# A change to a kernel

A Trainium2 kernel in raw Bass. Each change is traced through the code before it is run; then its result is given, and at the end why.

## The inputs

From the reference program:

~~~python
D_MODEL = 1024
BATCH = 1
SEQ = 128
DEPTH = 2
DEC_BATCH = 1
DEC_SEQ = 512
PAST_LEN = 256
GRID_W = 64
D_MIX = D_MODEL
N_DIFF_HEADS = 4
DIFF_HEAD_DIM = 64
DIFF_V_DIM = 2 * DIFF_HEAD_DIM
D_DIFF_QK = N_DIFF_HEADS * 2 * DIFF_HEAD_DIM
D_DIFF = N_DIFF_HEADS * DIFF_V_DIM
N_MLA_HEADS = 4
MLA_NOPE_DIM = 64
MLA_ROPE_DIM = 32
MLA_V_DIM = 128
Q_LORA = 256
KV_LORA = 128
D_MLA = N_MLA_HEADS * MLA_V_DIM
D_IN_PROJ = 2 * D_DIFF_QK + D_DIFF + Q_LORA + KV_LORA + MLA_ROPE_DIM
D_FF = 2816
N_EXPERTS = 8
TOP_K = 2
D_FF_EXPERT = 1408
N_DENSE = (DEPTH + 1) // 2
N_MOE = DEPTH // 2
ROPE_THETA = 10000.0
RMS_EPS = 1e-6
Q_BLOCK = 128
kernel_name = "hymba_diffmla_diffusion_step"
~~~

The reference program's inputs, by name, type and shape:

~~~text
x_prompt: float32 [1, 128, 1024]
x_sample: float32 [1, 512, 1024]
cache_diff_k: float32 [1, 2, 256, 4, 128]
cache_diff_v: float32 [1, 2, 256, 4, 128]
cache_mla_ckv: float32 [1, 2, 256, 128]
cache_mla_krope: float32 [1, 2, 256, 32]
c: float32 [1, 1024]
c_ctx: float32 [1024]
w_ada: float32 [2, 1024, 6144]
b_ada: float32 [2, 6144]
norm_mix_g: float32 [2, 1024]
norm_ffn_g: float32 [2, 1024]
w_in: float32 [2, 1024, 1952]
mla_q_norm_g: float32 [2, 256]
mla_kv_norm_g: float32 [2, 128]
w_uq: float32 [2, 256, 384]
w_uk: float32 [2, 128, 256]
w_uv: float32 [2, 128, 512]
diff_lq1: float32 [2, 64]
diff_lk1: float32 [2, 64]
diff_lq2: float32 [2, 64]
diff_lk2: float32 [2, 64]
diff_subln_g: float32 [2, 128]
w_o: float32 [2, 1024, 1024]
w_gate: float32 [1, 1024, 2816]
w_up: float32 [1, 1024, 2816]
w_down: float32 [1, 2816, 1024]
router: float32 [1, 1024, 8]
moe_w_gate: float32 [1, 8, 1024, 1408]
moe_w_up: float32 [1, 8, 1024, 1408]
moe_w_down: float32 [1, 8, 1408, 1024]
final_norm_g: float32 [1024]
~~~

## The kernel

This version passes the check below. Parts that the changes do not touch are left out, as marked.

~~~python
import math
from contextlib import ExitStack
import numpy as np
import concourse.bass as bass
from concourse import mybir
P = 128
D_MODEL, KC = 1024, 8
N_LAT, N_PROMPT = 512, 128
T = N_LAT + N_PROMPT
TX = T + 2
TT = T // P
PAST = 256
NKEY = PAST + T
KT = NKEY // P
LAT_KEYS = PAST + N_LAT
DEPTH = 2
HEADS, HD = 4, 64
QL, KVL, ROPE, NOPE = 256, 128, 32, 64
MQK = NOPE + ROPE
D_FF, FC = 2816, 22
NE, D_FFE, FCE = 8, 1408, 11
SLOTS = 17
GRID_W, THETA, EPS = 64, 10000.0, 1e-6
D_SCALE, M_SCALE = HD ** -0.5, MQK ** -0.5
ITEMS = HEADS * TT
N_ITEMS = HEADS * (TT - 1) + 1
def items_before(l, f):
    return (2 * l + f) * N_ITEMS
V_BADA, V_MIX, V_FFN, V_FIN, V_QN, V_KVN, V_SUB = 0, 96, 112, 128, 136, 140, 142
NV = 144
RING, RING_F = 3, 2048
SUBS_KEPT, SUB_F = 2, 1024
TH = T // 2
GAINS_EARLY = 5
FF_HALF = (range(0, 12), range(12, FC))
MRING, PIECE_F = 9, 2048
# ... lines 37 to 48 left out
EPIECES = expert_pieces()
NPC = len(EPIECES)
# ... lines 51 to 83 left out
def rows_at(j):
    return rows_until_down(KC, 0) if j == len(FF_HALF[0]) else rows_until(j)
# ... lines 86 to 114 left out
def plan():
    main, aux = {}, {}
    main_freed, aux_freed = [], []
    def m(label, sem, val):
        main[label] = len(main_freed)
        main_freed.append((sem, val))
    def left_out():
        main[("left out", len(main_freed))] = len(main_freed)
        main_freed.append(main_freed[-3])
    def x(label, sem, val):
        aux[label] = len(aux_freed)
        aux_freed.append((sem, val))
# ... lines 127 to 130 left out
    for l in range(DEPTH):
# ... lines 132 to 168 left out
        if l == 0:
            x(("norm", l, "ffn"), "var_ready", 4 * l + 4)
            for half, js in enumerate(FF_HALF):
# ... lines 172 to 174 left out
                for d in range(KC):
                    m(("down", half, d), "x_upd", 8 + 8 * half + d + 1)
        else:
            x(("logits",), "logits_out", 1)
            m(("token_sq",), "var_ready", 4 * l + 4)
# ... lines 180 to 193 stand in the diff
MAIN, AUX, MAIN_FREED, AUX_FREED = plan()
NO_PRODUCT = {n for label, n in MAIN.items() if label[0] in ("left out", "prompt_scores", "ada0", "kr")}
NOT_COUNTED = {n for label, n in AUX.items() if label[0] in ("ada0", "logits") or label[-1] in ("ckv", "cq")}
def products(label):
    n = MAIN[label]
    return 1 + next(k for k in range(n) if n - 1 - k not in NO_PRODUCT)
# ... lines 200 to 202 left out
def sub_pieces():
    subs, labels = [], []
    n_first = 0
    def add(label, piece, ks, cs, group, sem="main_done"):
        labels.append(label)
        value = {"main_done": MAIN, "aux_done": AUX}[sem][group] + 1 if sem != "down_first" else group
# ... lines 209 to 217 left out
        for half in range(2):
# ... lines 219 to 238 left out
def sub_slots():
    slots, last, latest, shared = [], [], {}, 0
# ... lines 241 to 266 left out
def build(nc, d):
    f32, i32, u32 = mybir.dt.float32, mybir.dt.int32, mybir.dt.uint32
# ... lines 269 to 275 stand in the diff
    w_ada = d["w_ada"].rearrange("l (k p) n -> l p k n", p=P)
    w_in = d["w_in"].rearrange("l (k p) n -> l p k n", p=P)
# ... lines 278 to 285 left out
    with ctx:
        def sb(name, shape, dt=f32):
            return ctx.enter_context(nc.sbuf_tensor(name, shape, dt))
        sems = {}
        def sem(name):
            sems[name] = ctx.enter_context(nc.semaphore(name))
            return sems[name]
        x_t = sb("x_t", [P, KC, T])
# ... lines 294 to 305 left out
        ident, ones, before = sb("ident", [P, P]), sb("ones", [P, P]), sb("before", [P, P])
# ... lines 307 to 316 left out
        silu = sb("silu", [P, 2, KC])
        prompt_tok = sb("prompt_tok", [P, HEADS, P])
        ada_rows_t = sq[:, :, 0:512]
        router_w = sb("router_w", [P, KC, NE])
        lg = sb("lg", [P, TT, NE])
        rt = sb("rt", [P, 8, TT, NE])
# ... lines 323 to 333 stand in the diff
        AR = ATT + 2 * 512 + RING * RING_F + SMALL_W + KC * TX + 2 * SUBS_KEPT * SUB_F
        HT = KC * TX
        zone_at = (nc.sbuf_base + 31) // 32 * 32
        zone = sb("zone", [P, HT + AR])
        h_t = zone[:, 0:HT].rearrange("p (k n) -> p k n", k=KC)[:, :, 0:T]
        arena = zone[:, HT:HT + AR]
        at = [0]
# ... lines 341 to 366 left out
        in_cos = nc.alloc_sbuf_tensor_at("in_cos", [P, RING_F], f32, offset=early_place)
# ... lines 368 to 392 left out
        HJ = len(FF_HALF[0])
# ... lines 394 to 398 left out
        spare = arena[:, h_split_at + (HJ - KC) * T:h_split_at + KC * TX]
# ... lines 400 to 405 left out
        at[0] = 0
        def zcut(n, pat=None, **kw):
            a = zone[:, at[0]:at[0] + n]
            at[0] += n
            return a.rearrange(pat, **kw) if pat else a
        def zsplit(name, shape, dt=f32r):
            n = int(np.prod(shape[1:]))
            a = nc.alloc_sbuf_tensor_at(name, shape, dt, offset=zone_at + 4 * at[0])
            at[0] += n
            return a
        mraw_f32 = zone[:, 0:MRING * PIECE_F]
        mraw = zsplit("mraw", [P, MRING, PIECE_F], f32)
        xg_at, small_at, tok_at = MRING * PIECE_F, HT + ATT + 1024 + RING * RING_F, HT + h_split_at
# ... lines 419 to 421 left out
        htok = zone[:, tok_at:tok_at + TT * D_MODEL].rearrange("p (t n) -> p t n", t=TT)
        assert xg_at + HT <= HT + ATT + 1024 and small_at + 2 * D_MODEL <= tok_at
        assert tok_at + TT * D_MODEL <= HT + sub_at
        onehot = rb[:].rearrange("p (t n) -> p t n", t=TT)
# ... lines 426 to 451 stand in the diff
        def pair(n):
# ... lines 453 to 461 left out
        const_in, small_in, vec_in, cond_gates = sem("const_in"), sem("small_in"), sem("vec_in"), sem("cond_gates")
# ... lines 463 to 466 left out
        layer_w_in, cache_k_in, cache_v_in, cache_c_in = ([sem(f"{n}{l}") for l in range(DEPTH)] for n in
                                                          ("layer_w_in", "cache_k_in", "cache_v_in", "cache_c_in"))
        kr_copied, kr_summed, kr_done, uq_out = (sem(n) for n in ("kr_copied", "kr_summed", "kr_done", "uq_out"))
        main_done, aux_done = sem("main_done"), sem("aux_done")
# ... lines 471 to 475 left out
        sq_ready, sq_used, acc_ready = sem("sq_ready"), sem("sq_used"), sem("acc_ready")
        var_ready, std_ready, xn_ready, h_ready = sem("var_ready"), sem("std_ready"), sem("xn_ready"), sem("h_ready")
        head_sq, hvar_ready, hstd_ready, tok_normed = (sem(n) for n in ("head_sq", "hvar_ready", "hstd_ready", "tok_normed"))
        lora_ready, raw_ready, rot_used, rope_done = (sem(n) for n in ("lora_ready", "raw_ready", "rot_used", "rope_done"))
# ... lines 480 to 485 left out
        x_upd = sem("x_upd")
# ... lines 487 to 493 left out
        htok_scaled, htok_ready = sem("htok_scaled"), sem("htok_ready")
        no_tokens, tokens_out, tokens_in, rows_out = (sem(n) for n in ("no_tokens", "tokens_out", "tokens_in", "rows_out"))
# ... lines 496 to 501 left out
        m_arrived = [sem(f"m_arrived{i}") for i in range(MRING)]
        w_hi_ready, w_split, pc_done = sem("w_hi_ready"), sem("w_split"), sem("pc_done")
        xs_in, esilu_ready, eact_ready = sem("xs_in"), sem("esilu_ready"), sem("eact_ready")
# ... lines 505 to 517 stand in the diff
        def turn_bank(c):
# ... lines 519 to 521 left out
        def pieces_done(s, n):
            return SPLITS + NPC * s + n + 1
# ... lines 524 to 578 left out
        def _(sp):
# ... lines 580 to 626 left out
            def expert_piece(e, n):
# ... lines 628 to 633 left out
                sp.dma_start(dst, src).then_inc(m_arrived[n % MRING], 16)
            sp.wait_ge(mod_rows, 2 * len(MODS))
            for c in range(2):
                sp.dma_start(gate_rows[c].rearrange("(k p) -> p k", p=P), mod[:, 1, 40:48, c], allow_slow_non_contiguous=True).then_inc(cond_gates, 16)
# ... lines 638 to 640 left out
            sp.wait_ge(pv_evac, items_before(DEPTH, 0))
# ... lines 642 to 651 stand in the diff
            for n in range(FREE_EARLY):
                expert_piece(0, n)
            for t in range(TT):
                sp.wait_ge(htok_ready, t + 1)
                sp.dma_start(token_rows[t * P:(t + 1) * P, :], htok[:, t, :]).then_inc(rows_out, 16)
            sp.wait_ge(slots_ready, 1)
            with sp.Fori(0, SLOTS - 1) as s:
                e = expert(s)
                for n in range(MRING, NPC):
                    sp.wait_ge(w_split, NPC * s + n + 1 - MRING)
                    expert_piece(e, n)
                e = expert(s + 1)
                for n in range(MRING):
                    sp.wait_ge(w_split, NPC * s + n + 1 + NPC - MRING)
                    expert_piece(e, n)
            e = expert(SLOTS - 1)
            for n in range(MRING, NPC):
                sp.wait_ge(w_split, NPC * (SLOTS - 1) + n + 1 - MRING)
                expert_piece(e, n)
            sp.wait_ge(w_split, NPC * (SLOTS - 1) + MRING + FIN_SLOT + 1)
# ... lines 672 to 682 stand in the diff
        def _(pool):
            steps_done = [0]
            def link(ins):
                steps_done[0] += 1
                ins.then_inc(pool_step, 1)
                pool.wait_ge(pool_step, steps_done[0])
# ... lines 689 to 701 left out
            def rope_item(l, r):
# ... lines 703 to 709 left out
                nc.gpsimd.tensor_tensor(out[:, 0:N_LAT], out[:, 0:N_LAT], rtmp[:, n % 2, :], ALU.add).then_inc(rope_done, 1)
            for l in range(DEPTH):
# ... lines 712 to 727 left out
                for h in range(HEADS):
# ... lines 729 to 773 stand in the diff
                pool.wait_ge(xs_in, 16 * (s + 1))
# ... lines 775 to 800 stand in the diff
            act.wait_ge(cond_zero, 1)
# ... lines 802 to 806 left out
            def square(l, kind, k, src, view=lambda a: a):
# ... lines 808 to 810 left out
                nc.scalar.activation(view(sq[:, n % 2, :]), src, ACT.Square).then_inc(sq_ready, 1)
# ... lines 812 to 820 left out
            def modulate(n, l, which, split=True, ks=range(KC)):
                for k in ks:
                    act.wait_ge(xn_ready, 8 * n + k + 1)
                    s0 = 0 if which == 0 else 24
                    for c, (a, b) in enumerate(((0, N_LAT), (N_LAT, T))):
                        ins = nc.scalar.activation(h_t[:, k, a:b], h_t[:, k, a:b], ACT.Identity,
                                                   bias=mod[:, l, s0 + k, c:c + 1],
                                                   scale=gain[:, l, which, k, c:c + 1])
# ... lines 829 to 852 left out
            for l in range(DEPTH):
# ... lines 854 to 931 left out
                def attention(f, between, ahead=lambda i: None):
# ... lines 933 to 952 left out
                    def values_out(i):
# ... lines 954 to 967 left out
                        for n, h in enumerate(heads):
                            ins = nc.scalar.activation(m_out(qt)[:, h, :], ps[:, o + P * n:o + P * n + P], ACT.Copy,
                                                       scale=stat[:, HEADS * qt + h, 4:5])
                        ins.then_inc(pv_evac, 1)
                    def squares(i):
                        qt, heads, _ = item(f, i)
                        act.wait_ge(pv_evac, base + i + 1)
                        for h in heads:
                            ins = nc.scalar.activation(sq[:, i % 2, P * h:P * h + P], d_tok[:, qt, h, :], ACT.Square,
                                                       accum_out=stat[:, HEADS * qt + h, 6:7])
# ... lines 978 to 1022 left out
                def turned_hi(f, tt, n):
                    act.wait_ge(o_turned, N_TURN * l + n + 1)
                    nc.scalar.activation(h_hi[:, 4 * f:4 * f + 4, tt * P:(tt + 1) * P],
                                         ps[:, O_AT:O_AT + 512].rearrange("p (h n) -> p h n", h=4), ACT.Copy,
                                         scale=subg[:, l:l + 1] if f == 0 else 1.0).then_inc(o_hi, 1)
# ... lines 1028 to 1068 left out
                if l == 0:
                    for half, js in enumerate(FF_HALF):
# ... lines 1071 to 1088 left out
                        for d_ in range(KC):
# ... lines 1090 to 1092 left out
                            if half:
# ... lines 1094 to 1100 left out
                                if d_ == 0:
                                    nc.scalar.activation(f_hi[:, :, T:TX], mod[:, 1, 0:8, :], ACT.Copy).then_inc(shift_hi, 1)
            act.wait_ge(groups_done, 4 * DEPTH + 4)
            nc.scalar.activation(logits_t[:, 0:TH], ps[:, 3072:3072 + TH], ACT.Copy)
            nc.scalar.activation(logits_t[:, TH:TX], ps[:, 3584:3584 + TX - TH], ACT.Copy).then_inc(logits_out, 1)
# ... lines 1106 to 1109 left out
            for t in range(TT):
                act.wait_ge(main_done, MAIN[("htok", t)] + 1)
                o = 1024 * (MAIN[("htok", t)] % 3)
                nc.scalar.activation(htok[:, t, :], ps[:, o:o + 1024], ACT.Copy, scale=token_rstd[:, t:t + 1]).then_inc(htok_scaled, 1)
# ... lines 1114 to 1133 stand in the diff
                                     ACT.Copy).then_inc(ehi_ready, 1)
            def piece_hi(s, n):
                act.wait_ge(*expert_arrival(s, n))
                act.wait_ge(pc_done, NPC * s + n + 1)
                a = slice(0, piece_size(n % NPC))
                nc.scalar.activation(w_hi[:, n % SPLITS, a], mraw[:, n % MRING, a], ACT.Copy).then_inc(w_hi_ready, 1)
            def expert_hi(s, last):
# ... lines 1141 to 1144 left out
                def silu(c):
                    act.wait_ge(pc_done, pieces_done(s, EPIECE_AT["gate", c, 4]))
# ... lines 1147 to 1150 left out
                def turned(c):
# ... lines 1152 to 1155 left out
                    else:
                        dst, kn = ea_hi[:, BLK[c][0]:BLK[c][1], :], BLK[c][1] - BLK[c][0]
                        act.wait_ge(pc_done, pieces_done(s, -1))
# ... lines 1159 to 1162 left out
                turned(0)
                silu(1)
# ... lines 1165 to 1177 stand in the diff
                turned("xa")
# ... lines 1179 to 1215 stand in the diff
        @block.vector
        def _(dve):
            steps_done = [0]
            def link(ins):
                steps_done[0] += 1
                ins.then_inc(dve_step, 1)
                dve.wait_ge(dve_step, steps_done[0])
# ... lines 1223 to 1234 left out
            def make_gain(l, which, k0=0, k1=KC):
                at = (V_MIX, V_FFN)[which] + 8 * l
# ... lines 1237 to 1332 left out
            def key_rope(l):
                rows = slice(NOPE, MQK)
# ... lines 1335 to 1351 left out
            def query_sum(l):
                dve.wait_ge(rot_used, 9 * l + 9)
                for h in range(HEADS):
                    rows = slice(ROPE * h, ROPE * h + ROPE)
# ... lines 1356 to 1669 left out
            nc.vector.tensor_scalar(token_rstd, ps[:, o:o + T].rearrange("p (t n) -> p t n", n=P)[:, :, 0], 1.0 / D_MODEL, EPS, ALU.mult, ALU.add).then_inc(var_ready, 1)
# ... lines 1671 to 1679 left out
            nc.vector.tensor_tensor(lg[:, TT - 1], lg[:, TT - 1], by_c[:, 1], ALU.add).then_inc(lg_ready, 1)
# ... lines 1681 to 1684 left out
                return a.rearrange("p t e o -> p t (e o)")
# ... lines 1686 to 1691 stand in the diff
            link(nc.vector.tensor_tensor(flat(cmp_b[:]), flat(cmp_b[:]), small[:, 0:64].unsqueeze(1).to_broadcast([P, TT, NE * NE]), ALU.mult))
            link(nc.vector.tensor_tensor(flat(cmp_a[:]), flat(cmp_a[:]), flat(cmp_b[:]), ALU.add))
            link(nc.vector.reduce_sum(rt[:, 1], cmp_a[:], AXX))
            nc.vector.tensor_scalar(rt[:, 4], rt[:, 1], 2.0, None, ALU.is_lt).then_inc(sel_ready, 1)
            link(nc.vector.tensor_scalar(rt[:, 2], rt[:, 1], 0.0, None, ALU.is_equal))
            link(nc.vector.tensor_scalar(rt[:, 3], rt[:, 1], 1.0, None, ALU.is_equal))
            link(nc.vector.reduce_max(rv[:, 0], lg[:], AXX))
            nc.vector.tensor_tensor(rt[:, 0], lg[:], rv[:, 0].unsqueeze(2).to_broadcast([P, TT, NE]), ALU.subtract).then_inc(lmax_ready, 1)
            def step(ins):
                steps_done[0] += 1
                ins.then_inc(dve_step, 1)
                return steps_done[0]
# ... lines 1704 to 1738 left out
            a = step(nc.vector.tensor_tensor(rt[:, 5], rank, cnt[:, 3].unsqueeze(1).to_broadcast(to_all), ALU.add))
            after(b)
            b = step(nc.vector.reciprocal(rv[:, 8], rv[:, 7]))
# ... lines 1742 to 1749 stand in the diff
            after(a)
            nc.vector.tensor_tensor(rv[:, 0], rv[:, 1], rv[:, 2], ALU.min).then_inc(rows_done, 1)
            nc.vector.tensor_copy(rowi[:], rv[:, 1:3]).then_inc(rows_ready, 1)
            def slots_known():
                c17 = cmp_b[:, 0:2].rearrange("p t a b -> p (t a b)")[:, 0:SLOTS * 7].rearrange("p (a b) -> p a b", a=SLOTS)
# ... lines 1755 to 1760 left out
            for t in range(TT):
                nc.vector.tensor_scalar(onehot[:, t], iota, rv[:, 0, t:t + 1], None, ALU.is_equal).then_inc(onehot_ready, 1)
                add_shift(t)
            slots_known()
            def piece_lo(s, n):
                dve.wait_ge(*expert_arrival(s, n))
                dve.wait_ge(w_hi_ready, NPC * s + n + 1)
# ... lines 1768 to 1774 left out
            def expert_lo(s, last):
# ... lines 1776 to 1809 left out
                if last:
                    return
                turned("xa")
                ahead(18, 19)
# ... lines 1814 to 1826 stand in the diff
            piece_lo(0, 1)
# ... lines 1828 to 1870 stand in the diff
            LAT, PRM = slice(0, N_LAT), slice(N_LAT, T)
            def claim_main(label):
                m = MAIN[label]
                if m >= 3:
                    name, val = MAIN_FREED[m - 3]
                    pe.wait_ge(sems[name], val)
                return main_pair(label)
            def claim_aux(label):
                n = AUX[label]
                if n >= 1:
                    name, val = AUX_FREED[n - 1]
                    pe.wait_ge(sems[name], val)
                return AUXP
# ... lines 1884 to 1959 left out
            for l in range(DEPTH):
# ... lines 1961 to 2018 left out
                def key_sums():
                    rows = slice(NOPE, MQK)
# ... lines 2021 to 2283 left out
            for k in range(KC):
                pe.wait_ge(xg_ready, k + 1)
                for half in range(2):
                    g = 3 - half if k == KC - 1 else k % 4
                    wide, last = TH + 2 * half, (4, 5, 7 if half else 6, 3 if half else 7)[g]
# ... lines 2289 to 2324 left out
            nc.tensor.matmul(counts.rearrange("p (r n) -> p r n", r=3), ones[:], sel, start=True, stop=True).then_inc(aux_done, aux_products(("rank",)))
# ... lines 2326 to 2331 left out
            def x_transposes(half):
                bank = turn_bank(("xa", "xb")[half])
                for k in range(4):
# ... lines 2335 to 2358 stand in the diff
                                               htok[:, t, (4 * half + k) * P:(4 * half + k + 1) * P], onehot[:, t, :],
# ... lines 2360 to 2368 stand in the diff
                return nc.tensor.matmul(out, a_hi, b_hi, start=False, stop=stop)
            def expert_products(s, last):
# ... lines 2371 to 2383 left out
                def use(*ns):
                    for n in ns:
# ... lines 2386 to 2403 left out
                        ins.then_inc(pc_done, 1)
# ... lines 2405 to 2416 left out
                if not last:
                    tr("xa")
                use(15, 16)
# ... lines 2420 to 2441 stand in the diff
    rows, cols = (t // GRID_W).astype(np.float32), (t % GRID_W).astype(np.float32)
    def axial(width):
        half = width // 4
        freqs = np.float32(THETA) ** (-np.arange(half, dtype=np.float32) / np.float32(half))
# ... lines 2446 to 2454 left out
    out = {"cos_d": np.concatenate([c, c]), "sin_d": np.concatenate([s, s])}
    c, s = axial(ROPE)
    out["cos_m"], out["sin_m"] = np.tile(c, (HEADS, 1)), np.tile(s, (HEADS, 1))
    out["ident"] = np.eye(P, dtype=np.float32)
# ... lines 2459 to 2465 stand in the diff
_WEIGHTS = ["w_in", "w_uq", "w_uk", "w_uv", "w_o", "w_gate", "w_up", "w_down", "router",
            "moe_w_gate", "moe_w_up", "moe_w_down"]
_OUTS = {"y": (T, D_MODEL), "new_k": (DEPTH, P, HEADS, N_PROMPT), "new_v": (DEPTH, N_PROMPT, HEADS * P),
         "new_ckv": (DEPTH, P, N_PROMPT), "new_kr": (DEPTH, ROPE, N_PROMPT)}
# ... lines 2470 to 2516 left out
~~~

## The check

Each version is built for the chip and then run in the instruction-level simulator with its race detector on. The run must end, and the outputs must be finite and agree with the reference within bounds. A version can fail by a data race, a semaphore race, a deadlock, NaN or inf, wrong values, a read of memory that it has not written, or a refusal by the build. The simulator fills memory that was never written with NaN and refuses most reads of bytes that still belong to an earlier tile.

## Change 1, to the kernel above

~~~diff
--- before.py
+++ after.py
@@ -180,14 +180,12 @@
             m(("token_logits",), "lg_ready", 1)
             for t in range(TT):
                 m(("htok", t), "htok_scaled", t + 1)
+            m(("xtok", 0), "x_copied", 1)
+            left_out()
+            m(("xtok", 1), "x_copied", 2)
             x(("rank",), "onehot_ready", TT)
-            for t in range(TT - 1):
-                if len(main_freed) % 3 == 2:
-                    left_out()
-                m(("xtok", t), "x_turned", t + 1)
             while len(main_freed) % 3 != 2:
                 left_out()
-            x(("xtok", TT - 1), "x_turned", TT)
             for t in range(TT):
                 m(("moe", t), "x_upd", 32 + t + 1)
     return main, aux, main_freed, aux_freed
@@ -269,7 +267,7 @@
     ACT, ALU, AXX = mybir.ActivationFunctionType, mybir.AluOpType, mybir.AxisListType.X
     token_rows = nc.dram_tensor("token_rows", (T, D_MODEL), f32).ap()
     slot_tokens = nc.dram_tensor("slot_tokens", (SLOTS * P, P), i32).ap()
-    yslots = nc.dram_tensor("yslots", ((SLOTS - 1) * P, D_MODEL), f32).ap()
+    yslots = nc.dram_tensor("yslots", ((SLOTS - 1) * P + 1, D_MODEL), f32).ap()
     gate_rows = nc.dram_tensor("gate_rows", (2, D_MODEL), f32).ap()
     shift_rows = nc.dram_tensor("shift_rows", (2, D_MODEL), f32).ap()
     silu_rows = nc.dram_tensor("silu_rows", (2, P, KC), f32).ap()
@@ -323,11 +321,12 @@
         rv = sb("rv", [P, 12, TT])
         cnt = sb("cnt", [P, 4, NE])
         rowi, row_at = sb("rowi", [P, 2, TT], u32), sb("row_at", [P, 2, TT], u32)
-        rw = sb("rw", [P, 9, TT])
+        rw = sb("rw", [P, 6, TT])
         eps_t, sums = sb("eps_t", [P, 3]), sb("sums", [P, 2, TT])
         slot_e = sb("slot_e", [P, SLOTS])
         slot_i = sb("slot_i", [P, SLOTS], i32)
-        token_of = sb("token_of", [P, 16], i32)
+        token_of, slot_info = sb("token_of", [P, 16], i32), sb("slot_info", [P, 16], i32)
+        slot_weight = slot_info[:].bitcast(f32)[:, 1:2]
         token_i = nc.alloc_sbuf_tensor_at("token_i", [P, TT, P], i32, offset=sq_place + 4 * T)
         SMALL_W = 2 * 384 + 256 + 512 + KC * ROPE + T
         ATT = 4 * NKEY + 4 * T + 4 * NKEY + NKEY + 2 * T + NKEY + 4 * LAT_KEYS + 2 * LAT_KEYS
@@ -426,26 +425,25 @@
         token_rstd, router32 = rv[:, 11], cond32[:, :, 0:NE]
         w_hi = zsplit("w_hi", [P, SPLITS, PIECE_F])
         w_lo = zsplit("w_lo", [P, SPLITS, PIECE_F])
-        xs_at = at[0]
-        xs_hi, xs_lo = zsplit("xs_hi", [P, KC, P]), zsplit("xs_lo", [P, KC, P])
+        xs_hi = zsplit("xs_hi", [P, KC, P])
         ea_hi, ea_lo = zsplit("ea_hi", [P, FCE, P]), zsplit("ea_lo", [P, FCE, P])
         xs = zcut(D_MODEL)
         eact = zcut(D_FFE)
         esil = zcut(2 * 512, "p (s n) -> p s n", s=2)
+        assert at[0] >= tok_at + TT * D_MODEL
+        xs_lo = zsplit("xs_lo", [P, KC, P])
+        spare = zcut(D_MODEL)
+        second_at = at[0]
         ybuf = zcut(D_MODEL)
-        spare = zcut(D_MODEL)
+        token_line = [token_i, nc.alloc_sbuf_tensor_at("token_i2", [P, TT, P], i32, offset=zone_at + 4 * second_at)]
         assert at[0] <= HT + AR
-        FIN_SLOT = 5
+        FIN_SLOT, X_ROWS = 2, 2
         fin_row = mraw_f32[:, FIN_SLOT * PIECE_F:FIN_SLOT * PIECE_F + D_MODEL]
-        def picked(t, c):
-            if t == 0:
-                return xs if c else spare
-            return mraw_f32[:, D_MODEL * (2 * t - 2 + c):D_MODEL * (2 * t - 1 + c)]
-        gate_row = [in_cos[:, c * D_MODEL:(c + 1) * D_MODEL] for c in range(2)]
+        slot_gate = in_cos[:, 0:D_MODEL]
+        def picked(t):
+            return (in_cos[:, D_MODEL:2 * D_MODEL], spare, xs)[t] if t < X_ROWS + 1 else mraw_f32[:, D_MODEL * (t - 3):D_MODEL * (t - 2)]
         iota_row, hot_part, hot = sq[:, 0, 0:P], sq[:, 0, P:2 * P], sq[:, 1].rearrange("p (t n) -> p t n", t=TT)
         hot_t = rb[:]
-        def x_tok(t):
-            return x_t[:, :, t * P:(t + 1) * P]
         def as_blocks(row):
             return row.rearrange("p (k n) -> p k n", k=KC)
         ps = ctx.enter_context(nc.psum_tensor("ps", [P, 8 * 512], f32))
@@ -505,13 +503,13 @@
         etr_done, ehi_ready, etr_evac, y_evac, y_stored = (sem(n) for n in ("etr_done", "ehi_ready", "etr_evac", "y_evac", "y_stored"))
         y_left = sem("y_left")
         gathered = [sem(f"gathered{i}") for i in range(TT)]
-        x_turned, rows_in, weights_ready = (sem(n) for n in ("x_turned", "rows_in", "weights_ready"))
+        gates_in, rows_in, weights_ready = (sem(n) for n in ("gates_in", "rows_in", "weights_ready"))
+        y_gated, x_copied = sem("y_gated"), sem("x_copied")
         hot_ready, hot_turned, hot_out, row_at_ready = (sem(n) for n in ("hot_ready", "hot_turned", "hot_out", "row_at_ready"))
-        first_weighed, both_weighed, y_half, first_half = (sem(n) for n in ("first_weighed", "both_weighed", "y_half", "first_half"))
+        info_in, first_row_half = sem("info_in"), sem("first_row_half")
         y_out, kv_out = sem("y_out"), sem("kv_out")
         dve_step, pool_step = sem("dve_step"), sem("pool_step")
         FREE_EARLY = -(-HT // PIECE_F)
-        X_FIRST = 2
         shift_for = [shift_row[t // (TT - 1)] for t in range(TT)]
         G_EACT, G_ETR = len(CHUNKS), 5
         TR_OF = {0: 0, 1: 1, 2: 2, "xa": 3, "xb": 4}
@@ -642,10 +640,6 @@
             sp.wait_ge(kv_out, 16 * 4 * DEPTH)
             for c in range(2):
                 sp.dma_start(shift_row[c], shift_rows[c].partition_broadcast(P)).then_inc(shift_rows_moved, 16)
-            sp.wait_ge(rope_done, 9 * DEPTH)
-            sp.wait_ge(cond_gates, 48)
-            for c in range(2):
-                sp.dma_start(gate_row[c], gate_rows[c].partition_broadcast(P)).then_inc(rows_in, 16)
             for n in range(FREE_EARLY, MRING):
                 expert_piece(0, n)
             sp.wait_ge(main_done, MAIN[("o", 1, KC - 1)] + 1)
@@ -672,11 +666,10 @@
             sp.dma_start(fin_row, d["fin"]).then_inc(rows_in, 16)
             for t in range(TT - 1):
                 sp.wait_ge(h_ready, 8 * 2 + t + 1)
-                sp.dma_start(as_blocks(d["y"][t * P:(t + 1) * P, :]), x_tok(t)).then_inc(y_out, 16)
+                sp.dma_start(d["y"][t * P:(t + 1) * P, :], picked(t)).then_inc(y_out, 16)
             for half in range(2):
                 sp.wait_ge(h_ready, 8 * 2 + TT + half)
-                sp.dma_start(d["y"][T - P:T, 512 * half:512 * half + 512].rearrange("p (k n) -> p k n", k=4),
-                             x_tok(TT - 1)[:, 4 * half:4 * half + 4]).then_inc(y_out, 16)
+                sp.dma_start(d["y"][T - P:T, 512 * half:512 * half + 512], picked(TT - 1)[:, 512 * half:512 * half + 512]).then_inc(y_out, 16)
             sp.wait_ge(y_out, 16 * (TT + 1))
             sp.wait_ge(kv_out, 16 * 4 * DEPTH)
         @block.gpsimd
@@ -729,45 +722,51 @@
                     nc.gpsimd.tensor_copy(q_t[NOPE:MQK, h, N_LAT:T], raw_m[ROPE * h:ROPE * h + ROPE, N_LAT:T]).then_inc(prompt_q, 1)
                 if l == 0:
                     pool.dma_start(slot_tokens, d["no_tokens"]).then_inc(no_tokens, 16)
+                    pool.dma_start(yslots[(SLOTS - 1) * P:(SLOTS - 1) * P + 1, :], d["zero_row"]).then_inc(no_tokens, 16)
             pool.wait_ge(w_used, 8 * (len(ADA_FIRST) + len(ADA_PAIRS)))
             pool.wait_ge(prompt_q, HEADS * DEPTH)
             nc.gpsimd.tensor_copy(router32, router_w[:]).then_inc(router_ready, 1)
             pool.wait_ge(acc_ready, 4)
-            pool.dma_start(token_i[:], d["token_i"]).then_inc(no_tokens, 16)
+            for c in range(2):
+                pool.dma_start(token_line[c][:], d["token_i"]).then_inc(no_tokens, 16)
             pool.wait_ge(rows_ready, 1)
-            pool.wait_ge(no_tokens, 32)
+            pool.wait_ge(no_tokens, 64)
             for t in range(TT):
                 for c in range(2):
                     pool.indirect_dma_start(
                         out=slot_tokens, out_offset=bass.IndirectOffsetOnAxis(ap=rowi[:, c, t:t + 1], axis=0),
-                        in_=token_i[:, t, :], in_offset=None).then_inc(tokens_out, 16)
+                        in_=token_line[c][:, t, :], in_offset=None).then_inc(tokens_out, 16)
             pool.wait_ge(tokens_out, 16 * 2 * TT)
             def slot_tokens_in(at):
                 pool.dma_start(token_of[:], slot_tokens[at, 0:16]).then_inc(tokens_in, 16)
             def slot_x():
                 pool.indirect_dma_start(out=xs, out_offset=None, in_=token_rows,
                                         in_offset=bass.IndirectOffsetOnAxis(ap=token_of[:, 0:1], axis=0)).then_inc(xs_in, 16)
+            def slot_info_in(s):
+                pool.dma_start(slot_info[:], slot_tokens[bass.ds(s * P, P), 0:16]).then_inc(info_in, 16)
+            def slot_gate_in():
+                pool.indirect_dma_start(out=slot_gate, out_offset=None, in_=gate_rows,
+                                        in_offset=bass.IndirectOffsetOnAxis(ap=slot_info[:, 2:3], axis=0)).then_inc(gates_in, 16)
             slot_tokens_in(slice(P, 2 * P))
+            slot_info_in(0)
             pool.wait_ge(tokens_in, 16)
             pool.wait_ge(rows_out, 16 * TT)
             pool.wait_ge(etr_done, 2)
             slot_x()
+            pool.wait_ge(rope_done, 9 * DEPTH)
+            pool.wait_ge(cond_gates, 48)
+            pool.wait_ge(info_in, 16)
+            slot_gate_in()
             pool.drain().then_inc(y_left, 1)
             pool.wait_ge(weights_ready, 1)
-            rows, in_last, local, keep, step = rv[:, 1:3], rw[:, 0:2], rw[:, 2:4], rw[:, 4:6], rw[:, 6:9]
-            link(nc.gpsimd.tensor_scalar(in_last, rows, float(P * (SLOTS - 1)), None, ALU.is_ge))
-            link(nc.gpsimd.tensor_scalar(local, rows, -float(P * (SLOTS - 1)), None, ALU.add))
-            link(nc.gpsimd.tensor_scalar(keep, in_last, -1.0, 1.0, ALU.mult, ALU.add))
-            nc.gpsimd.tensor_tensor(keep, keep, rv[:, 9:11], ALU.mult)
-            link(nc.gpsimd.tensor_tensor(step[:, 2], rv[:, 2], rv[:, 1], ALU.subtract))
-            for c in range(2):
-                link(nc.gpsimd.tensor_tensor(step[:, c], step[:, 2], in_last[:, c], ALU.mult))
-                link(nc.gpsimd.tensor_tensor(step[:, c], rows[:, c], step[:, c], (ALU.add, ALU.subtract)[c]))
-            nc.gpsimd.tensor_copy(row_at[:], step[:, 0:2])
+            rows, local, at = rv[:, 1:3], rw[:, 0:2], rw[:, 2:4]
+            nc.gpsimd.tensor_scalar(local, rows, -float(P * (SLOTS - 1)), None, ALU.add)
+            link(nc.gpsimd.tensor_scalar(at, rows, float(P * (SLOTS - 1)), None, ALU.min))
+            nc.gpsimd.tensor_copy(row_at[:], at)
             pool.drain().then_inc(row_at_ready, 1)
             for t in range(TT):
-                link(nc.gpsimd.tensor_scalar(hot[:, t], iota_row, local[:, 0, t:t + 1], rv[:, 9, t:t + 1], ALU.is_equal, ALU.mult))
-                link(nc.gpsimd.tensor_scalar(hot_part, iota_row, local[:, 1, t:t + 1], rv[:, 10, t:t + 1], ALU.is_equal, ALU.mult))
+                nc.gpsimd.tensor_scalar(hot[:, t], iota_row, local[:, 0, t:t + 1], None, ALU.is_equal)
+                link(nc.gpsimd.tensor_scalar(hot_part, iota_row, local[:, 1, t:t + 1], None, ALU.is_equal))
                 link(nc.gpsimd.tensor_tensor(hot[:, t], hot[:, t], hot_part, ALU.add))
             pool.drain().then_inc(hot_ready, 1)
             with pool.Fori(0, SLOTS - 2) as s:
@@ -775,26 +774,45 @@
                 slot_tokens_in(bass.ds((s + 2) * P, P))
                 pool.wait_ge(y_evac, s + 2)
                 pool.dma_start(yslots[bass.ds(s * P, P), :], ybuf).then_inc(y_stored, 16)
+                slot_info_in(s + 1)
                 pool.wait_ge(etr_done, 2 + G_ETR + 5 * s + TR_OF["xb"] + 1)
                 pool.wait_ge(tokens_in, 16 * (s + 2))
                 pool.wait_ge(y_stored, 16 * (s + 1))
+                pool.wait_ge(info_in, 16 * (s + 2))
                 pool.sem_inc(y_left, 1)
                 slot_x()
+                slot_gate_in()
             s = SLOTS - 2
             pool.wait_ge(y_evac, s + 2)
             pool.dma_start(yslots[s * P:(s + 1) * P, :], ybuf).then_inc(y_stored, 16)
+            slot_info_in(SLOTS - 1)
             pool.wait_ge(y_stored, 16 * (s + 1))
             pool.sem_inc(y_left, 1)
+            pool.wait_ge(info_in, 16 * SLOTS)
+            slot_gate_in()
             pool.wait_ge(xs_in, 16 * (SLOTS - 1))
             pool.wait_ge(row_at_ready, 1)
             pool.wait_ge(etr_done, 2 + G_ETR + 5 * (SLOTS - 2) + TR_OF["xb"] + 1)
-            for t in range(TT):
-                if t:
-                    pool.wait_ge(w_split, NPC * (SLOTS - 1) + MRING + t)
-                for c in range(2):
-                    pool.indirect_dma_start(
-                        out=picked(t, c), out_offset=None, in_=yslots,
-                        in_offset=bass.IndirectOffsetOnAxis(ap=row_at[:, c, t:t + 1], axis=0)).then_inc(gathered[t], 16)
+            def rows_at(c, t):
+                return bass.IndirectOffsetOnAxis(ap=row_at[:, c, t:t + 1], axis=0)
+            def rows_in_place(t):
+                pool.indirect_dma_start(out=picked(t), out_offset=None, in_=yslots, in_offset=rows_at(0, t)).then_inc(gathered[t], 16)
+            def rows_added(c, t):
+                if c:
+                    pool.wait_ge(gathered[t], 16)
+                pool.indirect_dma_start(out=picked(t), out_offset=None, in_=yslots, in_offset=rows_at(c, t),
+                                        compute_op=ALU.add).then_inc(gathered[t], 16)
+            pool.wait_ge(x_copied, X_ROWS)
+            for t in range(X_ROWS):
+                rows_added(0, t)
+            rows_in_place(X_ROWS)
+            for t in range(X_ROWS + 1):
+                rows_added(1, t)
+            pool.wait_ge(w_split, NPC * (SLOTS - 1) + MRING + 1)
+            for t in range(X_ROWS + 1, TT):
+                rows_in_place(t)
+            for t in range(X_ROWS + 1, TT):
+                rows_added(1, t)
         @block.scalar
         def _(act):
             act.wait_ge(cond_gates, 16)
@@ -1114,20 +1132,14 @@
                 if t == 2:
                     act.wait_ge(lmax_ready, 1)
                     nc.scalar.activation(rt[:, 0], rt[:, 0], ACT.Exp).then_inc(lexp_ready, 1)
-            def x_copied(t):
-                if t < TT - 1:
-                    act.wait_ge(main_done, MAIN[("xtok", t)] + 1)
-                    o = 1024 * (MAIN[("xtok", t)] % 3)
-                else:
-                    act.wait_ge(aux_done, AUX[("xtok", t)] + 1)
-                    o = 3072
-                nc.scalar.activation(x_tok(t), as_blocks(ps[:, o:o + 1024]), ACT.Copy).then_inc(x_turned, 1)
             act.wait_ge(htok_scaled, TT - 1)
             nc.scalar.activation(ps[:, 2048:3072].rearrange("p (k n) -> p k n", k=KC), ident[:].unsqueeze(1).to_broadcast([P, KC, P]),
                                  ACT.Copy, scale=0.0).then_inc(first_zero, 1)
-            x_copied(0)
-            for t in range(1, X_FIRST):
-                x_copied(t)
+            act.wait_ge(rope_done, 9 * DEPTH)
+            for t in range(X_ROWS):
+                act.wait_ge(main_done, MAIN[("xtok", t)] + 1)
+                o = 1024 * (MAIN[("xtok", t)] % 3)
+                nc.scalar.activation(picked(t), ps[:, o:o + 1024], ACT.Copy).then_inc(x_copied, 1)
             def tr_hi(dst, bank, n, kn):
                 act.wait_ge(etr_done, n)
                 nc.scalar.activation(dst, ps[:, 512 * bank:512 * bank + kn * P].rearrange("p (k n) -> p k n", k=kn),
@@ -1165,13 +1177,8 @@
                 ahead(9, 10, 11, 12)
                 turned(1)
                 silu(2)
-                if last:
-                    act.wait_ge(row_at_ready, 1)
-                    weigh_first(0)
                 ahead(13, 14, 15, 16)
                 turned(2)
-                if last:
-                    weigh_first(1)
                 ahead(17)
                 if last:
                     return
@@ -1179,37 +1186,21 @@
                 ahead(18, 19)
                 turned("xb")
                 ahead(20)
-            def weigh_first(t):
-                act.wait_ge(gathered[t], 32)
-                nc.scalar.activation(picked(t, 0), picked(t, 0), ACT.Copy, scale=rw[:, 4, t:t + 1]).then_inc(first_weighed, 1)
             for n in range(SPLITS):
                 piece_hi(0, n)
-                if n + X_FIRST < TT - 1:
-                    x_copied(n + X_FIRST)
             for half in range(2):
                 tr_hi(xs_hi[:, 4 * half:4 * half + 4, :], turn_bank(("xa", "xb")[half]), half + 1, 4)
-            x_copied(TT - 1)
             act.wait_ge(rows_out, 16 * TT)
             with act.Fori(0, SLOTS - 1) as s:
                 expert_hi(s, False)
             expert_hi(SLOTS - 1, True)
             act.wait_ge(hot_turned, 1)
             nc.scalar.activation(hot_t, ps[:, 1024:1024 + T], ACT.Copy).then_inc(hot_out, 1)
-            def last_rows(half):
-                act.wait_ge(pc_done, pieces_done(SLOTS - 1, NPC - 2 + half))
-                act.wait_ge(y_left, SLOTS)
-                nc.scalar.activation(ybuf[:, 512 * half:512 * half + 512], ps[:, 3072 + 512 * half:3584 + 512 * half],
-                                     ACT.Copy).then_inc(y_half, 1)
-            weigh_first(2)
-            weigh_first(3)
-            last_rows(0)
-            weigh_first(4)
-            last_rows(1)
             act.wait_ge(ones_ready, 2)
             nc.scalar.activation(eps_t[:, 1:2], eps_t[:, 0:1], ACT.Sqrt)
             for t in range(TT):
                 act.wait_ge(x_upd, 32 + t + 1)
-                nc.scalar.activation(as_blocks(picked(t, 0)), x_tok(t), ACT.Square, accum_out=sums[:, 0, t:t + 1]).then_inc(sq_ready, 1)
+                nc.scalar.activation(eact[:, 0:D_MODEL], picked(t), ACT.Square, accum_out=sums[:, 0, t:t + 1]).then_inc(sq_ready, 1)
                 act.wait_ge(sq_ready, sq_at(DEPTH, "fin", 0) + t + 1)
                 nc.scalar.activation(sums[:, 1, t:t + 1], sums[:, 0, t:t + 1], ACT.Sqrt, bias=eps_t[:, 0:1],
                                      scale=1.0 / D_MODEL).then_inc(std_ready, 1)
@@ -1686,6 +1677,10 @@
             def add_shift(t):
                 dve.wait_ge(htok_scaled, t + 1)
                 dve.wait_ge(shift_rows_moved, 64)
+                if t == 0:
+                    nc.vector.tensor_tensor(htok[:, 0, 0:512], htok[:, 0, 0:512], shift_for[0][:, 0:512], ALU.add).then_inc(first_row_half, 1)
+                    nc.vector.tensor_tensor(htok[:, 0, 512:1024], htok[:, 0, 512:1024], shift_for[0][:, 512:1024], ALU.add).then_inc(htok_ready, 1)
+                    return
                 nc.vector.tensor_tensor(htok[:, t, :], htok[:, t, :], shift_for[t], ALU.add).then_inc(htok_ready, 1)
             link(nc.vector.tensor_tensor(cmp_a[:], by_o, by_e, ALU.is_gt))
             link(nc.vector.tensor_tensor(cmp_b[:], by_o, by_e, ALU.is_equal))
@@ -1742,8 +1737,9 @@
             after(a)
             by_place = [step(nc.vector.tensor_tensor(part[c], rt[:, 2 + c], rt[:, 5], ALU.mult)) for c in range(2)]
             after(b)
+            dve.wait_ge(no_tokens, 64)
             for c in range(2):
-                step(nc.vector.tensor_tensor(rv[:, 9 + c], rv[:, 5 + c], rv[:, 8], ALU.mult))
+                step(nc.vector.tensor_tensor(token_line[c][:].bitcast(f32)[:, :, 1], rv[:, 5 + c], rv[:, 8], ALU.mult))
             for c in range(2):
                 after(by_place[c])
                 a = step(nc.vector.reduce_sum(rv[:, 1 + c], part[c], AXX))
@@ -1814,13 +1810,13 @@
                 turned("xb")
                 dve.wait_ge(pc_done, pieces_done(s, NPC - 1))
                 dve.wait_ge(y_left, s + 1)
-                nc.vector.tensor_copy(ybuf, ps[:, 3072:4096]).then_inc(y_evac, 1)
+                dve.wait_ge(gates_in, 16 * (s + 1))
+                nc.vector.scalar_tensor_tensor(ybuf, ps[:, 3072:4096], slot_weight, slot_gate, ALU.mult, ALU.mult).then_inc(y_evac, 1)
             nc.vector.drain().then_inc(eact_ready, G_EACT)
             nc.vector.drain().then_inc(y_evac, 1)
             nc.vector.tensor_copy(iota_row, iota)
             piece_lo(0, 0)
             nc.vector.drain().then_inc(weights_ready, 1)
-            dve.wait_ge(rows_out, 16 * TT)
             for half in range(2):
                 a = slice(4 * half, 4 * half + 4)
                 tr_lo(xs_lo[:, a, :], xs_hi[:, a, :], turn_bank(("xa", "xb")[half]), half + 1, 4)
@@ -1828,43 +1824,33 @@
             with dve.Fori(0, SLOTS - 1) as s:
                 expert_lo(s, False)
             expert_lo(SLOTS - 1, True)
-            def weigh_both(t):
-                dve.wait_ge(first_weighed, t + 1)
-                nc.vector.scalar_tensor_tensor(picked(t, 0), picked(t, 1), rw[:, 5, t:t + 1], picked(t, 0),
-                                               ALU.mult, ALU.add).then_inc(both_weighed, 1)
-            for t in range(TT):
-                weigh_both(t)
+            for half in range(2):
+                a = slice(512 * half, 512 * half + 512)
+                dve.wait_ge(pc_done, pieces_done(SLOTS - 1, NPC - 2 + half))
+                dve.wait_ge(y_left, SLOTS)
+                dve.wait_ge(gates_in, 16 * SLOTS)
+                nc.vector.scalar_tensor_tensor(ybuf[:, a], ps[:, 3072:4096][:, a], slot_weight, slot_gate[:, a],
+                                               ALU.mult, ALU.mult).then_inc(y_gated, 1)
             def update(t):
                 o = 1024 * (MAIN[("moe", t)] % 3)
+                dve.wait_ge(gathered[t], 32)
+                dve.wait_ge(main_done, MAIN[("moe", t)] + 1)
+                nc.vector.tensor_tensor(picked(t), ps[:, o:o + 1024], picked(t), ALU.add).then_inc(x_upd, 1)
+            def last_norm(t):
                 if t == 0:
-                    dve.wait_ge(rows_in, 48)
-                    dve.wait_ge(both_weighed, 1)
-                    dve.wait_ge(first_half, 1)
-                    for half in range(2):
-                        a = slice(512 * half, 512 * half + 512)
-                        if half:
-                            dve.wait_ge(main_done, MAIN[("moe", t)] + 1)
-                        link(nc.vector.tensor_tensor(picked(t, 1)[:, a], ps[:, o:o + 1024][:, a], gate_row[0][:, a], ALU.mult))
-                        ins = nc.vector.tensor_tensor(x_tok(t)[:, 4 * half:4 * half + 4], x_tok(t)[:, 4 * half:4 * half + 4],
-                                                      as_blocks(picked(t, 1))[:, 4 * half:4 * half + 4], ALU.add)
-                    ins.then_inc(x_upd, 1)
-                    return
-                dve.wait_ge(main_done, MAIN[("moe", t)] + 1)
-                dve.wait_ge(both_weighed, t + 1)
-                link(nc.vector.tensor_tensor(picked(t, 1), ps[:, o:o + 1024], gate_row[t // (TT - 1)], ALU.mult))
-                nc.vector.tensor_tensor(x_tok(t), x_tok(t), as_blocks(picked(t, 1)), ALU.add).then_inc(x_upd, 1)
-            def last_norm(t):
+                    dve.wait_ge(rows_in, 16)
                 dve.wait_ge(std_ready, 4 * DEPTH + t + 1)
                 link(nc.vector.reciprocal(sums[:, 1, t:t + 1], sums[:, 1, t:t + 1]))
                 parts = 2 if t == TT - 1 else 1
+                w = D_MODEL // parts
                 for n in range(parts):
-                    a = slice(KC // parts * n, KC // parts * (n + 1))
-                    nc.vector.scalar_tensor_tensor(x_tok(t)[:, a], x_tok(t)[:, a], sums[:, 1, t:t + 1], as_blocks(fin_row)[:, a],
+                    a = slice(w * n, w * n + w)
+                    nc.vector.scalar_tensor_tensor(picked(t)[:, a], picked(t)[:, a], sums[:, 1, t:t + 1], fin_row[:, a],
                                                    ALU.mult, ALU.mult).then_inc(h_ready, 1)
-            for t in range(TT):
+            update(0)
+            for t in range(1, TT):
                 update(t)
-                if t:
-                    last_norm(t - 1)
+                last_norm(t - 1)
             last_norm(TT - 1)
         @block.tensor
         def _(pe):
@@ -2335,24 +2321,20 @@
                     ins = nc.tensor.transpose(ps[:, 512 * bank + k * P:512 * bank + (k + 1) * P],
                                               xs[:, (4 * half + k) * P:(4 * half + k + 1) * P], ident[:])
                 return ins
-            def x_turn(t):
-                if t < TT - 1:
-                    claim_main(("xtok", t))
-                    o, done, by = 1024 * (MAIN[("xtok", t)] % 3), main_done, products(("xtok", t))
-                else:
-                    claim_aux(("xtok", t))
-                    pe.wait_ge(w_split, 1)
-                    o, done, by = 3072, aux_done, 1
+            for t in range(X_ROWS):
+                claim_main(("xtok", t))
+                o = 1024 * (MAIN[("xtok", t)] % 3)
                 for k in range(KC):
                     ins = nc.tensor.transpose(ps[:, o + k * P:o + (k + 1) * P], x_t[:, k, t * P:(t + 1) * P], ident[:])
-                ins.then_inc(done, by)
-            for t in range(X_FIRST):
-                x_turn(t)
+                ins.then_inc(main_done, 1)
             pe.wait_ge(first_zero, 1)
             for t in range(TT):
-                pe.wait_ge(htok_ready, t + 1)
                 pe.wait_ge(onehot_ready, t + 1)
                 for half in range(2):
+                    if t or half:
+                        pe.wait_ge(htok_ready, t + 1)
+                    else:
+                        pe.wait_ge(first_row_half, 1)
                     bank = turn_bank(("xa", "xb")[half])
                     for k in range(4):
                         ins = nc.tensor.matmul(ps[:, 512 * bank + k * P:512 * bank + (k + 1) * P],
@@ -2360,9 +2342,6 @@
                                                start=t == 0 and k == 0, stop=t == TT - 1 and k == 3)
                     if t == TT - 1:
                         ins.then_inc(etr_done, (1, 1 + G_ETR)[half])
-                if t + X_FIRST < TT - 1:
-                    x_turn(t + X_FIRST)
-            x_turn(TT - 1)
             def split_product(out, a_hi, a_lo, b_hi, b_lo, start, stop):
                 nc.tensor.matmul(out, a_lo, b_hi, start=start, stop=False)
                 nc.tensor.matmul(out, a_hi, b_lo, start=False, stop=False)
@@ -2420,22 +2399,22 @@
                 if not last:
                     tr("xb")
                 use(17)
+            pe.wait_ge(x_copied, X_ROWS)
             with pe.Fori(0, SLOTS - 1) as s:
                 expert_products(s, False)
             expert_products(SLOTS - 1, True)
-            pe.wait_ge(hot_out, 1)
             for t in range(TT):
-                pe.wait_ge(both_weighed, t + 1)
                 claim_main(("moe", t))
                 o = 1024 * (MAIN[("moe", t)] % 3)
+                if t >= X_ROWS:
+                    for k in range(KC):
+                        nc.tensor.matmul(ps[:, o + k * P:o + (k + 1) * P], x_t[:, k, t * P:(t + 1) * P], ident[:], start=k % 4 == 0, stop=False, is_transpose=True)
+                if t == 0:
+                    pe.wait_ge(hot_out, 1)
                 for half in range(2):
-                    nc.tensor.matmul(ps[:, o + 512 * half:o + 512 * half + 512], ident[:], picked(t, 0)[:, 512 * half:512 * half + 512],
-                                     start=True, stop=False)
-                    pe.wait_ge(y_half, half + 1)
+                    pe.wait_ge(y_gated, half + 1)
                     ins = nc.tensor.matmul(ps[:, o + 512 * half:o + 512 * half + 512], hot_t[:, t * P:(t + 1) * P],
-                                           ybuf[:, 512 * half:512 * half + 512], start=False, stop=True)
-                    if t == 0 and half == 0:
-                        ins.then_inc(first_half, 1)
+                                           ybuf[:, 512 * half:512 * half + 512], start=t < X_ROWS, stop=True)
                 ins.then_inc(main_done, products(("moe", t)))
 def constants():
     t = np.arange(N_LAT)
@@ -2459,7 +2438,9 @@
     out["before"] = np.triu(np.ones((P, P), np.float32), 1)
     small = np.concatenate([np.tril(np.ones((NE, NE)), -1).ravel(), np.r_[-1, np.arange(1, TT) * P], np.arange(SLOTS) * P])
     group = np.tile(np.eye(32), (4, 1))
-    out["token_i"] = np.broadcast_to(np.arange(T, dtype=np.int32).reshape(TT, P).T[:, :, None], (P, TT, P))
+    token = np.arange(T, dtype=np.int32).reshape(TT, P).T[:, :, None]
+    out["token_i"] = np.where(np.arange(P) == 2, token // N_LAT, token).astype(np.int32)
+    out["zero_row"] = np.zeros((1, D_MODEL), np.float32)
     out["no_tokens"] = np.zeros((SLOTS * P, P), np.int32)
     out["small"] = np.concatenate([np.broadcast_to(small, (P, small.size)), group], axis=1).astype(np.float32)
     return out
~~~

### Trace

1. Hunks in order.
 - Plan: `m(("xtok", 0)...)`, `left_out()`, `m(("xtok", 1)...)` replace the four main xtok entries and the aux one.
 - `yslots` grows to 2049 rows.
 - `rw` shrinks to 6; `slot_info` and `slot_weight` are new.
 - The zone is recut: `xs_lo`, `spare`, `ybuf`, and `token_i2` over `ybuf`; `FIN_SLOT` is 2; `picked(t)` is one row buffer.
 - Semaphores `gates_in`, `y_gated`, `x_copied`, `info_in`, `first_row_half` are new.
 - SP: the gate broadcasts are removed and `y` is stored from `picked`.
 - Pool: zero row, two token lines, gate gathers, accumulating gathers.
 - ACT: two x copies replace five, and the weighing is removed.
 - DVE: weights go into the token lines, a gated evacuation, `update`, `last_norm`.
 - PE: two x transposes early, then transposes into the moe banks.
 - Constants: `token_i` column 2 and `zero_row`.

2. Pair numbers in the plan. Let L be the index given to `("xtok", 0)`. The zeroing of `ps[:, 2048:3072]` waits `htok_scaled, TT - 1`, so htok 3 is the last user of pair 2, htok 4 is in pair 0, and L mod 3 is 1. Then xtok 0 is L (pair 1), the left-out entry is L+1 (pair 2), and xtok 1 is L+2 (pair 0). Neither x product lands on the zeroed pair. The while loop adds one left-out entry at L+3, and moe 0 to 4 take L+4 to L+8, in pairs 2, 0, 1, 2, 0.

3. Claims. xtok 0 waits the freeing of L-3, which is htok 2. xtok 1 waits that of L-1, which is htok 4 (`htok_scaled` 5). ACT makes those increments before its x copies, so the claims are met.

4. Counts on `main_done`. Do the increments reach the values waited for? A reader waits `main_done, MAIN[("xtok", t)] + 1`: L+1 for t=0 and L+3 for t=1. The ACT copy of htok 4 waits `MAIN[("htok", t)] + 1`, which is L, so the count stands at L after htok 4. The new PE loop ends each trip with `ins.then_inc(main_done, 1)`. Trip 0 brings L+1, and that wait is met. Trip 1 brings L+2, one less than L+3.

5. Does something else make up the left-out place? `left_out()` stores the label `("left out", n)`, and `NO_PRODUCT` collects every label whose first item is `"left out"`, so L+1 is in it. `products(label)` returns 1 plus the number of such places just before it: for n = L+2, k=0 tests L+1 (in the set) and k=1 tests L (not in it), giving 2. The removed `x_turn` used `by = ... products(("xtok", t))`, and under the old plan xtok 1 also followed a left-out entry, since L+1 mod 3 is 2. The skipped place was therefore paid for by the product itself. The unprinted lines around are unchanged, and the passing version needed the 2. A constant 1 leaves a permanent deficit of one.

6. Can a later increment fill it? The next printed `main_done` increments come from the moe products. Before them PE runs `pe.wait_ge(x_copied, X_ROWS)`, with X_ROWS = 2. `x_copied` reaches 2 only from ACT's second copy, the one waiting for L+3. ACT waits for PE and PE waits for ACT. PE can still finish the one-hot matmuls after `first_zero`, which ACT increments before the copies, but those increment `etr_done` only. Pool's gathers wait `x_copied` too, and DVE's `piece_lo(0, 0)` waits `w_hi_ready`, from an ACT `piece_hi` that comes after the stuck wait. Nothing breaks the circle.

7. Remaining places: zone sums. The printed `ahead(20)` with 18 pieces implies SPLITS = 3. Then `w_lo` ends at word 30720, `xs_hi` at 31744, `ea_lo` at 34560, `xs` at 35584, `eact` at 36992, `esil` at 38016, `xs_lo` at 39040, `spare` at 40064 and `ybuf` at 41088. HT + AR is 5136 + 36240 = 41376 words, so 288 words (1152 bytes) remain per partition. If `h_split_at` follows the small area, htok spans 32144 to 37264, and the new assert holds because 38016 exceeds 37264. `xs_lo` is clear of htok, which covers the removed DVE wait for that buffer.

8. Token lines. `no_tokens` gets 16 four times, 64, matching both waits. DVE's weight writes use `step`, and the later `after(a)` needs a higher `dve_step` total, so they finish before `rows_ready`. `token_i2` lies under `ybuf`, and DVE writes `ybuf` only after `y_left`, which Pool raises after the `tokens_out` wait.

9. Gate and info counts. `info_in` gets 1 + 15 + 1 = 17 loads, and `gates_in` likewise 17, matching `16 * SLOTS`. `slot_info` is reloaded only after `y_evac, s + 2`, by which time DVE has read the weight and waited for the gate gather. This closes.

10. Accumulating gathers. The Trainium skill's DMA page says an accumulate must wait for the earlier DMA's semaphore on the same bytes. `rows_added(1, t)` waits `gathered[t], 16`, and the first add waits `x_copied`. The add is issued from GpSimd, which that page requires. Clamped row 2048 exists and is filled by the zero row.

11. PSUM accumulation in moe 2 to 4: `start=k % 4 == 0` clears each bank once, the other transposes overwrite, and the hot matmul with `start=False` adds. The Trainium skill's PSUM page says an fp32 transpose sets the written bits, so the sum holds. `hot_out` is awaited at t=0, before pair 1 is reused at t=2.

12. Weighing: the layout, DMA and PSUM changes close on the printed lines. The one fault is certain on every schedule: the second x transpose adds 1 to `main_done` where the skipped place needs 2. ACT then stops at its second x copy before the expert pieces start, and PE stops at `x_copied`. The forecast is a hang.

Verdict before the run: it deadlocks (chance of passing: 4 in 100).

### Result

The version deadlocked.

~~~text
DeadlockException: Deadlock detected!
simulate(): machine quiescent with 10 timeline(s) still parked — deadlock:
  Core 0: ACT waits for PE, PE waits for ACT.
  The program has branches, so an instruction said to be still to come may never run.
  Core 0: ACT is stuck at I-2620 (Activation, kernel.py:1142): main_done (Sem126) is 153 and must be >= 154. PE I-13871 (Matmult, kernel.py:2416) would add 2, but comes 504 instructions after I-13265, where PE is stuck; 4 more instructions would add to it.
  Core 0: PE is stuck at I-13265 (RegisterMove, just after kernel.py:2340): x_copied (Sem244) is 1 and must be >= 2. ACT I-2620 (Activation, kernel.py:1142) would add 1, but ACT is stuck at it.
  Core 0: SP is stuck at I-13935 (FusedRegOps, just before kernel.py:632): w_split (Sem224) is 0 and must be >= 1. DVE I-5099 (TensorTensor, kernel.py:1765) would add 1, but DVE is stuck at it; 35 more instructions would add to it.
  Core 0: PL is stuck at I-895 (TensorScalarPtr, kernel.py:763): weights_ready (Sem242) is 0 and must be >= 1. DVE I-5100 (Drain, just before kernel.py:1769) would add 1, but comes 1 instruction after I-5099, where DVE is stuck.
  Core 0: DVE is stuck at I-
~~~

## Trying a fix

Steps 4 to 6 found this. ACT's line holds `main_done` at 153 with 154 needed: the second x copy's wait. PE's line holds `x_copied` at 1 with 2 needed. The constant 1 in the x transposes' increment set this off; it has to supply `products(("xtok", t))`. The message is cut at DVE.

~~~diff
--- before.py
+++ after.py
@@ -2327,5 +2327,5 @@
                 for k in range(KC):
                     ins = nc.tensor.transpose(ps[:, o + k * P:o + (k + 1) * P], x_t[:, k, t * P:(t + 1) * P], ident[:])
-                ins.then_inc(main_done, 1)
+                ins.then_inc(main_done, products(("xtok", t)))
             pe.wait_ge(first_zero, 1)
             for t in range(TT):
~~~

`products` gives 1 for x row 0 and 2 for x row 1, so `main_done` reaches 154, the second copy runs and `x_copied` reaches 2. The product of `("moe", 0)` already pays for its own left-out place. The risk is a second fault behind the stall, in the recut zone, the accumulating gathers or the transposes into the moe banks. The printed waits and sums there close, so a pass is likely. Chance of passing: 85 in 100.

The patched version passed the check.

The pass confirms that the count now closes and that no second fault was hidden behind the stall in the simulator; the patched version was not run on a chip. The patch cures the fault: it adds no wait, and it gives up no overlap and no part of the change. Raising only the second increment to a literal 2 would mend the same place. The pass does not prove each hunk of the change by itself.

## Why change 1 failed

The rule is in the kernel's own plan: a product that follows skipped places adds `products(label)`, its own place and those just before it that `NO_PRODUCT` holds, because readers wait for `MAIN[label] + 1`. The kernel before the change kept it, since `x_turn` took its increment from that call for every main x product. A chip would be harmed (not run): the Trainium skill's hang page lists an unsatisfiable set of semaphore waits as a cause of hangs.

The trace in hindsight. Step 5 decided it, by computing that the skipped place at L+1 makes `products` return 2 for the second x product; step 6 closed the circle through `x_copied`. The message bears out step 2's remainder: the needed 154 is L+3, so L is 151, which leaves 1 when divided by 3. The 2 that I-13871 would add fits the first moe product, which follows the skipped place L+3. Step 7 rests on an inferred SPLITS of 3 and a supposed `h_split_at`; step 8 leans on `after`, whose body is left out. The patched version's pass agrees with the conclusions of steps 7 to 11 in the simulator, without proving each one or settling the chip.

To carry over. When products are moved in a plan that skips places in a counted sequence, recount each producer's increment against the value its reader waits for; a constant 1 after skipped places leaves the count short by the number of places skipped.
